# A change to a kernel

A Trainium2 kernel in raw Bass for eight cores. Each change is traced through the code before it is run; then its result is given, and at the end why.

## The inputs

From the reference program:

~~~python
D_MODEL = 2048
BATCH = 4
SEQ = 2048
DEPTH = 1
D_MIX = D_MODEL
ATTN_WIDTH = D_MIX // 2
GMLP_WIDTH = D_MIX - ATTN_WIDTH
ATTN_HEAD_DIM = 128
N_ATTN_HEADS = ATTN_WIDTH // ATTN_HEAD_DIM
DIFF_HALF = ATTN_HEAD_DIM // 2
ROPE_DIM = DIFF_HALF // 4
ROPE_THETA = 500000.0
N_GMLP_HEADS = 8
GMLP_HEAD_DIM = GMLP_WIDTH // N_GMLP_HEADS
CHUNK = 128
Q_BLOCK = 128
QK_WIDTH = N_ATTN_HEADS * 2 * DIFF_HALF
IN_WIDTH = 2 * QK_WIDTH + ATTN_WIDTH + 2 * GMLP_WIDTH
D_FF = 5632
CONV_WIDTH = 3
PLE_DIM = 256
EPS = 1e-6
kernel_name = "hybrid_diffattn_gmlp_convffn_encoder"
def setup_inputs(seed: int = 0) -> dict:
    key = jax.random.key(seed)
    ks = jax.random.split(key, 24)
    f32 = jnp.float32
    nrm = lambda k, shape, s: jax.random.normal(k, shape, f32) * s
    gain = lambda k, shape: 1.0 + 0.05 * jax.random.normal(k, shape, f32)
    L = DEPTH
    x = jax.random.normal(ks[0], (BATCH, SEQ, D_MODEL), f32)
    p = jax.random.normal(ks[1], (DEPTH, BATCH, SEQ, PLE_DIM), f32)
    positions = jnp.broadcast_to(jnp.arange(SEQ, dtype=jnp.int32), (BATCH, SEQ))
    return {
        "x": x,
        "p": p,
        "positions": positions,
        "g_mix": gain(ks[2], (L, D_MODEL)),
        "w_in": nrm(ks[3], (L, D_MODEL, IN_WIDTH), D_MODEL ** -0.5),
        "lambda_q1": nrm(ks[4], (L, DIFF_HALF), 0.1),
        "lambda_k1": nrm(ks[5], (L, DIFF_HALF), 0.1),
        "lambda_q2": nrm(ks[6], (L, DIFF_HALF), 0.1),
        "lambda_k2": nrm(ks[7], (L, DIFF_HALF), 0.1),
        "g_subln": gain(ks[8], (L, ATTN_HEAD_DIM)),
        "gmlp_ln_g": gain(ks[9], (L, GMLP_WIDTH)),
        "gmlp_ln_b": nrm(ks[10], (L, GMLP_WIDTH), 0.02),
        "w_spatial": nrm(ks[11], (L, N_GMLP_HEADS, CHUNK, CHUNK), CHUNK ** -0.5),
        "b_spatial": gain(ks[12], (L, N_GMLP_HEADS, CHUNK)),
        "w_out": nrm(ks[13], (L, D_MIX, D_MODEL), D_MIX ** -0.5),
        "g_ffn": gain(ks[14], (L, D_MODEL)),
        "w_up": nrm(ks[15], (L, D_MODEL, 2 * D_FF), D_MODEL ** -0.5),
        "conv_w": nrm(ks[16], (L, CONV_WIDTH, 2 * D_FF), CONV_WIDTH ** -0.5),
        "conv_b": nrm(ks[17], (L, 2 * D_FF), 0.02),
        "w_down": nrm(ks[18], (L, D_FF, D_MODEL), D_FF ** -0.5),
        "g_ple": gain(ks[19], (L, D_MODEL)),
        "w_ple_gate": nrm(ks[20], (L, D_MODEL, D_MODEL), D_MODEL ** -0.5),
        "w_ple_up": nrm(ks[21], (L, PLE_DIM, D_MODEL), PLE_DIM ** -0.5),
        "g_final": gain(ks[22], (D_MODEL,)),
    }
~~~

## The kernel

This version passes the check below. Parts that the changes do not touch are left out, as marked.

~~~python
import itertools
import math
from contextlib import ExitStack
import numpy as np
import concourse.bass as bass
import concourse.mybir as mybir
from concourse.bass_utils import run_bass_kernel_spmd
F32 = mybir.dt.float32
BF16 = mybir.dt.bfloat16
I32 = mybir.dt.int32
AF = mybir.ActivationFunctionType
ALU = mybir.AluOpType
AX = mybir.AxisListType
D = 2048
S = 2048
NOWN = 1024
DFF = 5632
EPS = 1e-6
TWO_PI = 2.0 * math.pi
NB = 342
BLK = ((0, 342), (342, 342), (684, 342))
NT = 1026
GROUPS = ((0, 15), (15, 15), (30, 14))
OJ = list(range(8, 16)) + list(range(8))
class Sig:
    def __init__(self, sem, known):
        self.sem, self.known, self.n, self.value = sem, known, 0, {}
    def mark(self, key=None, by=1):
        self.n += by
        if key is not None:
            assert key not in self.value, key
            self.value[key] = self.n
        return self.sem, by
    def at(self, key):
        return self.sem, 1 if self.known is None else self.known[key]
def build_nc():
    known = build(None)[1]
    return build(known)[0]
def build(known):
    nc = bass.Bass("TRN2", target_bir_lowering=False, dynamic_dma_scratch_size=4096)
    def din(name, shape, dt=F32):
        return nc.dram_tensor(name, list(shape), dt, kind="ExternalInput").ap()
# ... lines 43 to 67 left out
    y_d = nc.dram_tensor("y", [16, 128, NOWN], F32, kind="ExternalOutput").ap()
    TOTAL = 225000 // 4
    with ExitStack() as es:
        big = es.enter_context(nc.sbuf_tensor("big", [128, TOTAL], F32))
        ps = es.enter_context(nc.psum_tensor("ps", [128, 8, 512], F32))
        sigs = {}
        def sig(name):
            s = Sig(es.enter_context(nc.semaphore(name)), None if known is None else known["sig"][name])
            sigs[name] = s
            return s
        top = [0]
        def carve(nbytes):
            o = top[0]
            top[0] += (nbytes + 31) // 32 * 32
            assert top[0] <= TOTAL * 4, top[0]
            return o
# ... lines 84 to 107 left out
        ZW = carve(6 * 4096)
        ZT = carve(2 * 4128)
        ZR = carve(4128)
        ZRO = carve(4128)
        ZS = carve(3 * 2080)
        onesf = V(carve(512), F32, 128)
        onesb = V(carve(256), BF16, 128)
# ... lines 115 to 126 left out
        ZQ = carve(1376)
# ... lines 128 to 136 left out
        XS = [V(o, F32, 1024) for o in [Z4 + i * 4096 for i in range(4)] + [Z5 + i * 4096 for i in range(4)]]
        SQ = [V(Z6 + i * 4096, F32, 1024) for i in range(2)]
        ACC = [V(Z6 + 8192 + i * 4096, F32, 1024) for i in range(2)]
        TC = V(ZT, F32, 1032)
        TS = V(ZT + 4128, F32, 1032)
        rown = V(ZR, F32, 1032)
        roth = V(ZRO, F32, 1024)
        KS = [V(ZS + i * 2080, BF16, 1040) for i in range(3)]
        KB = [V(ZS + i * 1040, BF16, 512) for i in range(6)]
        RT = [V(Z6 + 8256 + i * 2048, F32, 512) for i in range(4)]
        TO = [V(Z4 + i * 4096, F32, 1024) for i in range(2)]
# ... lines 148 to 156 left out
        SPT = [ut[0][:, 0:512], ut[1][:, 0:512]]
# ... lines 158 to 160 left out
        RQ = [V(ZRO + 640, F32, 342), V(ZRO + 2016, F32, 342)]
        ZH = [Z1 + 4104 * j + 2736 for j in range(8)]
        Pb = [V(o, BF16, 2, NB) for o in [ZT + i * 1368 for i in range(6)] + ZH[0:5] + [ZS + 4104]]
        NP = len(Pb)
        XO = V(ZS, F32, 2, NB)
        OO = V(ZS + 2736, F32, NB)
        qz = [V(o, BF16, 2, NB) for o in (ZRO + 2052, carve(1376))]
        RM = V(ZR + 2 * 1368, F32, NB)
        LA = V(ZR, F32, 2, NB)
        RP = [V(ZRO + i * 684, BF16, NB) for i in range(3)]
        SP3 = [V(o, BF16, NB) for o in (ZH[5], ZH[5] + 684, ZH[6])]
        RS = V(ZH[7], F32, NB)
        hsq = V(ZQ, F32, NB)
        h = V(Z1, F32, 16, NT)
        ZE = Z1 + 65664
# ... lines 176 to 191 left out
        def b3(ap):
            return ap[:, 0:3 * NB].rearrange("p (a b) -> p a b", a=3)
        def h2(j):
            return h[:, j, 0:1024].rearrange("p (a b) -> p a b", a=2)
        WK, WV, WKR, WQ, WO, WFF = 0, 6, 14, 28, 40, 88
# ... lines 197 to 208 left out
        WUP, WDN = {}, {}
# ... lines 210 to 217 left out
        WG = len(wsrc)
        wsrc += [wg_d[t] for t in range(16)]
        NWT = len(wsrc)
        MID = (0, 6, 1, 2, 7, 3, 4, 8, 5, 0, 9, 6, 1, 10, 2, 7, 11, 3, 4, 12, 8, 5, 0, 9, 6)
        def wslot(n):
            if n < 60:
                return n % 6
            if n < 85:
                return MID[n - 60]
            return (n - 84) % 6 if n < WG + 6 else n - WG
        WOFF = [ZW + i * 4096 for i in range(6)] + [Z3 + i * 4096 for i in range(8)] + [Z4 + 20480 + i * 4096 for i in range(2)]
        def wt(n, a=16, b=128):
            return V(WOFF[wslot(n)], BF16, a, b)
# ... lines 231 to 244 left out
        pe_s = sig("pe_scores")
        pe_o = sig("pe_attention_sums")
        pe_w = sig("pe_output_projection")
        pe_u = sig("pe_up")
# ... lines 249 to 270 left out
        def used(n, s, key):
            w_done[n] = (s, key)
        XB = ((xgb, 0, roth, 8), (xgb, 1, roth, 12), (xga, 0, rown, 0), (xga, 1, rown, 4))
        x_src = [xo_d[bk, i] for bk in range(2) for i in range(8)] + [xa_d[bk, i] for bk in range(2) for i in range(8)]
        x_src += [xh_d[i] for i in range(2)]
        MORE = {0: (0, 1, 2, 3), 2: (4,), 3: (5,), 4: (6,), 5: (7,)}
        SQN = [(b, i) for b in range(4) for i in range(1, 8)]
        VBANK = (6, 7, 0, 1, 2, 3)
        TB = ((0, 1, 2), (3, 4, 5))
        units = [(b, hh) for b in range(3) for hh in range(8)]
        TABLE = ["pos", "ang"] + [s + str(i) for i in range(2) for s in "ABCDEFGH"]
        side = [("halo", 0), ("halo", 1)] + [(s, 0) for s in TABLE] + [("norm", 0)] + [(s, 1) for s in TABLE]
        def side_steps(n):
            a = sum(1 + (i + 1) % 2 for i in range(n))
            return side[a:] if n == 31 else side[a:a + 1 + (n + 1) % 2]
        def placed(dst, src, r0, c, x0, n):
            d0 = 64 * c + r0
            return dst[d0:d0 + 8, :, x0:x0 + n], src[64 * c:64 * c + 64, 0:n]
        def vbank_before(n, b):
            return max((m for m in range(n) if VBANK[m % 6] == b), default=None)
        NSTEP = 32 * 24
        LAG = 4
        def behind(s):
            u, hs = s // 32, s % 32
            if hs == 4 and u >= 2:
                return [("sub", u - 2)]
            if hs in (14, 15) and u >= 1:
                return [("row", u - 1, hs - 14)]
            return []
        ring = [i for s in range(NSTEP) for i in [("e", s)] + behind(s)]
        ring += [("sub", 22), ("row", 23, 0), ("row", 23, 1), ("sub", 23)]
        ring_bank = {item: i % 4 for i, item in enumerate(ring)}
        ring_before = {item: ring[i - 4] for i, item in enumerate(ring) if i >= 4}
        assert ring_bank["sub", 22] == 0
        SPATIAL = {24: 0, 8 * 32 + 8: 15}
        SPATIAL.update({32 * u + 8 + 16 * i: 2 * u - 1 + i for u in range(1, 8) for i in range(2)})
        SPATIAL_HALO = 8 * 32 + 20
        FILL = (0, 0, 0, 1, 1, 1, 2, 1, 1, 1, 2, 1, 1, 1, 2, 1)
        proj = [(b, j, n) for b in range(2) for j in range(16) for n in range(16)]
        fills = {}
        at_ = 0
        for s_ in range(9 * 32 + 6, NSTEP + 3):
            n = FILL[(s_ - 3) % 16]
            fills[s_] = proj[at_:at_ + n]
            at_ += n
        assert at_ % 16 == 0 and at_ + 32 == len(proj), at_
        rest = [proj[at_:at_ + 16], proj[at_ + 16:at_ + 32]]
        flush = {}
        ready = []
        for s_ in range(NSTEP + LAG):
            ready += [(b, j) for b, j, n in fills.get(s_, ()) if n == 15]
            if s_ < NSTEP and s_ % 32 in (6, 22) and ready:
                flush[s_] = ready.pop(0)
        flush_end = ready + [(b, j) for r in rest for b, j, n in r if n == 15]
        def obank(b, j):
            return 4 if (b, j) == (1, 15) else 7
        LB = (5, 6, 7, 4, 0, 1)
        DB = ((6, 7), (0, 1), (2, 3), (4, 5))
# ... lines 329 to 334 left out
        GB = ((0, 384), (384, 384), (768, 256))
        POOL_LAST = (34, 38, 42, 45)
        def tensor_program(pe):
            def mm(out, lhsT, rhs, start, stop):
                return pe.matmul(out, lhsT=lhsT, rhs=rhs, start=start, stop=stop)
            def weight(n):
                pe.wait_ge(*w_in[wslot(n)].at(n))
            def key_tile(t, blk, b):
# ... lines 343 to 346 left out
                for kc in range(16):
                    if t == 2 and kc % 2 == 0:
                        pe.wait_ge(*a_x.at(("copy", blk, kc // 2)))
                    elif t == 2:
                        pe.wait_ge(*p_x.at(8 * blk + kc // 2))
                    m = mm(ps[:, b, :], wt(w)[:, kc, :], xg[:, kc, c0:c0 + 512], kc == 0, kc == 15)
                m.then_inc(*pe_k.mark(("k", t, blk)))
                if blk == 3:
                    used(w, pe_k, ("k", t, blk))
            def norm_sums(key, acc, n, tiles, b):
                mm(ps[:, b, 0:n], onesf, acc[:, 0:n], True, True).then_inc(*pe_k.mark(("row", key)))
                for t in range(tiles):
                    m = mm(ps[:, b + 1, t:t + 1], acc[:, t * 128:(t + 1) * 128], onesf[:, 0:1], True, True)
                m.then_inc(*pe_k.mark(("col", key)))
            for blk in range(4):
# ... lines 362 to 372 left out
            def value_bank(n):
                b = VBANK[n % 6]
                m = vbank_before(n, b)
                if m is not None:
                    pe.wait_ge(*a_x.at(("v", m)))
                elif b < 6:
                    pe.wait_ge(*d_x.at(("rest", b + 2, 3)))
                else:
                    pe.wait_ge(*d_x.at(("col", 3)))
                return b
            def value_mm(n, b, kc, half):
                i = n % 16
                xg, t = (xgb, i) if i < 8 else (xga, i - 8)
                return mm(ps[:, b, :], xg[:, kc, t * 128:(t + 1) * 128], wt(WV + 4 * half + kc // 4, 4, 512)[:, kc % 4, :], kc == 0, kc == 15)
            def value_side(n):
                if ("norm", 0) in side_steps(n):
                    pe.wait_ge(*d_x.at(("rest", 7, 3)))
                    pe.wait_ge(*d_x.at("halo_fold"))
                    norm_sums("halo", ACC[1], 2, 1, 4)
# ... lines 392 to 431 left out
            def own_tile(w, t, name):
                weight(w)
                for bi, (x0, n) in enumerate(BLK):
                    for kc in range(16):
                        m = mm(ps[:, TB[t % 2][bi], 0:n], wt(w)[:, kc, :], xga[:, kc, x0:x0 + n], kc == 0, kc == 15)
                m.then_inc(*pe_g.mark((name, t)))
                used(w, pe_g, (name, t))
            pe.wait_ge(*d_x.at(("halo_x", 1)))
            def gate_rows(t):
                if t >= 2:
                    pe.wait_ge(*d_g.at(("u", t - 2)))
                else:
                    pe.wait_ge(*d_x.at(("cos", 3 - t)))
                own_tile((16, 24)[t // 4] + t % 4, t, "u")
            def gate_values(half):
                w = (20, 36)[half]
                for t in range(9):
# ... lines 449 to 454 left out
                    for kc in range(16):
                        if t == 0 and kc % 4 == 0:
                            weight(w + kc // 4)
                        m = mm(ps[:, b, :], xga[:, kc, t * 128:(t + 1) * 128], wt(w + kc // 4, 4, 512)[:, kc % 4, :], kc == 0, kc == 15)
                    m.then_inc(*pe_g.mark(("v", n)))
                    if n == 9:
                        pe.wait_ge(*d_g.at(("q", 7)))
                        pe.wait_ge(*c_in["wsT"].at(0))
                        for i in range(2):
                            mm(ps[:, 4 + i, :], onesb, wsTb[:, 4 * i:4 * i + 4, :].rearrange("p a b -> p (a b)"), True, True).then_inc(
                                *pe_g.mark(("wsum", i)))
                for sx in range(4):
                    used(w + sx, pe_g, ("v", 9 * half + 8))
            for t in range(4):
                gate_rows(t)
# ... lines 470 to 483 left out
            def ring_free(item):
                before = ring_before.get(item)
                if before is None:
                    pe.wait_ge(*d_g.at(("q", 6 if ring_bank[item] < 3 else 7)))
                elif before[0] == "e":
                    pe.wait_ge(*a_e.at(before[1]))
                elif before[0] == "row":
                    pe.wait_ge(*a_n.at(("ln",) + before[1:]))
                else:
                    pe.wait_ge(*a_n.at(("rm_ln", before[1])))
            def scores(s):
                (b, hh), kt, c = units[s // 32], s % 32 // 2, s % 2
                if s % 32 == 0:
                    pe.wait_ge(*d_n.at(("qz", s // 32)))
                if s == 0:
                    for i in range(6):
                        pe.wait_ge(*kb_out[i].at("all"))
                ring_free(("e", s))
                mm(ps[:, ring_bank["e", s], 0:NB], kT[:, hh, kt * 128:(kt + 1) * 128], qz[s // 32 % 2][:, c, :], True, True).then_inc(*pe_s.mark(s))
            def weighted(s):
                (b, hh), kt, c, u = units[s // 32], s % 32 // 2, s % 2, s // 32
                pe.wait_ge(*a_e.at(s))
                if kt == 0 and u:
                    pe.wait_ge(*d_n.at(("xo", u - 1, c)))
                elif kt == 0:
                    pe.wait_ge(*d_g.at(("bias", 7)))
                m = mm(ps[:, 4 + c, 0:NB], Vt[:, kt, hh * 128:(hh + 1) * 128], Pb[s // 2 % NP][:, c, :], kt == 0, kt == 15)
                if kt == 15:
                    m.then_inc(*pe_o.mark(("o", u, c)))
            def row_sums(u, half):
                if half == 0:
                    if u:
                        pe.wait_ge(*d_n.at(("s3", u - 1)))
                    else:
                        pe.wait_ge(*a_g.at(("v", 16)))
                for w in range(16):
                    g = w % 4
                    m = mm(ps[32 * g:32 * g + 32, 6, 0:NB], onesb[:, 0:32], Pb[(16 * u + 8 * half + w // 2) % NP][:, w % 2, :],
                           half == 0 and w < 4, half == 1 and w >= 12)
                m.then_inc(*pe_o.mark(("sum", 2 * u + half)))
            bank7 = [(a_g, ("v", 17))]
            def spatial(n):
                grp, hh = n // 8, n % 8
                pe.wait_ge(*bank7[0][0].at(bank7[0][1]))
                if n == 0:
                    pe.wait_ge(*d_g.at(("vn", 8)))
                for i in range(4):
                    m = mm(ps[:, 7, i * 128:(i + 1) * 128], gel[:, 4 * grp + i, hh * 128:(hh + 1) * 128], wsTb[:, hh, :], True, True)
                m.then_inc(*pe_o.mark(("sp", n)))
                bank7[0] = (d_m, ("sp", n))
            def spatial_halo():
                pe.wait_ge(*bank7[0][0].at(bank7[0][1]))
                for hh in range(8):
                    m = mm(ps[:, 7, 2 * hh:2 * hh + 2], gel[:, 8, hh * 128:(hh + 1) * 128], wsTb[:, hh, 0:2], True, True)
                m.then_inc(*pe_o.mark("sp_halo"))
                bank7[0] = (d_m, "sp_halo")
            def sub_norm(u):
                ring_free(("sub", u))
                pe.wait_ge(*d_n.at(("sq3", u)))
                for n in range(3):
                    m = mm(ps[:, ring_bank["sub", u], 0:NB], onesb, SP3[n], n == 0, n == 2)
                m.then_inc(*pe_o.mark(("sub", u)))
            def row_sum(u, c):
                ring_free(("row", u, c))
                if u == 0:
                    pe.wait_ge(*c_in["sel"].at(0))
                pe.wait_ge(*d_n.at(("s3", u)))
                mm(ps[:, ring_bank["row", u, c], 0:NB], selw[:, c, :], RP[2], True, True).then_inc(*pe_o.mark(("row", u, c)))
            def project(b, j, n):
                kc = (n + 8) % 16
# ... lines 554 to 564 left out
                src = mixA if kc < 8 else mixG
                m = mm(ps[:, bk, 0:NB], wt(w)[:, kc, :], src[:, kc % 8, b * NB:(b + 1) * NB], n == 0, n == 15)
                if n == 15:
                    m.then_inc(*pe_w.mark((b, j)))
# ... lines 569 to 571 left out
            for s in range(NSTEP + LAG):
                u, hs = s // 32, s % 32
                if s < NSTEP:
                    scores(s)
                for b, j, n in fills.get(s, ()):
                    project(b, j, n)
                if s in SPATIAL:
                    spatial(SPATIAL[s])
                if s == SPATIAL_HALO:
                    spatial_halo()
                sa = s - LAG
                if sa >= 0 and sa % 32 not in (0, 1):
                    if sa % 32 in (2, 3):
                        weighted(sa - sa % 32 + 2 * (sa % 32 - 2))
                        weighted(sa - sa % 32 + 2 * (sa % 32 - 2) + 1)
                    else:
                        weighted(sa)
                if hs == 19:
                    row_sums(u, 0)
                if s >= 32 and hs == 4 or s == NSTEP + LAG - 1:
                    row_sums((s - 4) // 32 - (s < NSTEP), 1)
                for item in behind(s):
                    if item[0] == "sub":
                        sub_norm(item[1])
                    else:
                        row_sum(item[1], item[2])
            def last_tile(m_, n0, n1):
                w = WO + 32 + m_
                bk = LB[m_ % 6]
                if n0 == 0:
                    weight(w)
                    if m_ == 0:
                        pe.wait_ge(*d_n.at(("xo", 23, 1)))
                    elif m_ == 1:
                        pe.wait_ge(*d_n.at(("s3", 23)))
                    elif m_ in (2, 3):
# ... lines 608 to 614 left out
                for n in range(n0, n1):
# ... lines 616 to 620 left out
                    src = mixA if kc < 8 else mixG
                    m = mm(ps[:, bk, 0:NB], wt(w)[:, kc, :], src[:, kc % 8, 2 * NB:NT], n == 0, n == 15)
                if n1 == 16:
                    m.then_inc(*pe_w.mark((2, m_)))
# ... lines 625 to 641 left out
            def up_tile(f, w):
# ... lines 643 to 660 left out
                if f == 0:
                    for b in range(3):
# ... lines 663 to 665 left out
                        elif b == 2:
                            pe.wait_ge(*d_f.at(("ss", 0)))
                        mm(ps[:, 6 + b % 2, 0:NB], onesf, acc, True, True).then_inc(*pe_u.mark(("ss", b)))
            f = 0
            dn = 0
# ... lines 671 to 707 left out
            def norm_sum(bk, again, b):
                c0, n = GB[bk]
                mm(ps[:, b, 0:n], onesf, hac3[:, c0:c0 + n], True, True).then_inc(*pe_p.mark(("ss", bk, again)))
            for bk, (c0, n) in enumerate(GB):
                for j in range(16):
# ... lines 713 to 722 left out
                    if j == 3 and bk > 0:
                        pe.wait_ge(*d_p.at(("b", g - 4)))
                        pe.wait_ge(*p_g.at(("sum", bk - 1, 15)))
                        norm_sum(bk - 1, 1, 7)
                    for kc in range(16):
# ... lines 728 to 751 left out
            pe.wait_ge(*d_p.at(("a", 44)))
            pe.wait_ge(*p_g.at(("sum", 2, 13)))
            mm(ps[:, 0, 0:n], onesf, hac3[:, c0:c0 + n], True, False)
            pe.wait_ge(*a_p.at(("sq", 46)))
            mm(ps[:, 0, 0:n], onesf, sqc[0][:, 0:n], False, False)
            pe.wait_ge(*a_p.at(("sq", 47)))
            mm(ps[:, 0, 0:n], onesf, sqc[1][:, 0:n], False, True).then_inc(*pe_p.mark("last"))
        def scalar_program(ac):
            def act(out, in_, func, **kw):
                return ac.activation(out=out, in_=in_, func=func, **kw)
# ... lines 762 to 779 left out
            def norm(key, dst, n, tile, tiles):
                ac.wait_ge(*d_x.at(("row", key)))
                act(dst, dst, AF.Ln).then_inc(*a_x.mark(("row_ln", key)))
                ac.wait_ge(*a_x.at(("row_ln", key)))
                act(dst, dst, AF.Exp, scale=-0.5).then_inc(*a_x.mark(("row", key)))
                tok = rtok[:, tile:tile + tiles]
                ac.wait_ge(*d_x.at(("col", key)))
                act(tok, tok, AF.Ln).then_inc(*a_x.mark(("col_ln", key)))
                ac.wait_ge(*a_x.at(("col_ln", key)))
                act(tok, tok, AF.Exp, scale=-0.5).then_inc(*a_x.mark(("col", key)))
# ... lines 790 to 806 left out
            def value_side(n):
                for what, which in side_steps(n):
                    if what == "halo":
                        ac.wait_ge(*x_in[which].at(32 + which))
                        ac.wait_ge(*d_x.at(("add",) + SQN[26 + which]))
                        act(SQ[which], XS[which], AF.Square).then_inc(*a_x.mark(("sq", "halo", which)))
                    elif what == "norm":
                        norm("halo", rown[:, 1024:1026], 2, 16, 1)
                    elif what[0] == "G":
                        tab = ((TO, (TC, TS))[which][int(what[1])])[:, 0:(1024, NT)[which]]
                        ac.wait_ge(*d_t.at((which, "F" + what[1])))
                        act(tab, angk[:, 0:(1024, NT)[which]], AF.Sin).then_inc(*a_t.mark((which, what)))
            for n in range(32):
                i = n % 16
                T = 8 + i if i < 8 else i - 8
# ... lines 822 to 825 left out
                if n == 0:
                    ac.wait_ge(*d_x.at("lam"))
                half = n // 16
                act(Vt[:, T, half * 512:(half + 1) * 512], ps[:, VBANK[n % 6], :], AF.Copy, scale=rtok[:, T:T + 1]).then_inc(
                    *a_x.mark(("v", n)))
                value_side(n)
            def gate_values(half):
                for t in range(9):
                    n = 9 * half + t
                    T = t if t < 8 else 16
                    ac.wait_ge(*pe_g.at(("v", n)))
                    if n == 8:
                        ac.wait_ge(*a_x.at(("col", "halo")))
                    act(gel[:, t, half * 512:(half + 1) * 512], ps[:, 6 + n % 2, :], AF.Gelu, scale=rtok[:, T:T + 1]).then_inc(
                        *a_g.mark(("v", n)))
            def gate_rows(t):
                ac.wait_ge(*d_g.at(("u", t)))
                act(uT[:, t, 0:NT], ut[t % 2][:, 0:NT], AF.Gelu).then_inc(*a_g.mark(("u", t)))
# ... lines 844 to 853 left out
            def gate_rstd():
                ac.wait_ge(*d_g.at("mr"))
                act(mr, mr, AF.Ln).then_inc(*a_g.mark("mr_ln"))
                ac.wait_ge(*a_g.at("mr_ln"))
                act(mr, mr, AF.Exp, scale=-0.5).then_inc(*a_g.mark("mr"))
            def row_log(u, c):
                ac.wait_ge(*pe_o.at(("row", u, c)))
                if u:
                    ac.wait_ge(*d_n.at(("o", u - 1)))
                else:
                    ac.wait_ge(*d_g.at(("q", 7)))
                act(LA[:, c, :], ps[:, ring_bank["row", u, c], 0:NB], AF.Ln).then_inc(*a_n.mark(("ln", u, c)))
            def row_inverse(u):
                ac.wait_ge(*a_n.at(("ln", u, 1)))
                act(LA, LA, AF.Exp, scale=-1.0).then_inc(*a_n.mark(("inv", u)))
            def sub_log(u):
                if u == 0:
                    ac.wait_ge(*d_c.at("ones"))
                ac.wait_ge(*pe_o.at(("sub", u)))
                act(RM, ps[:, ring_bank["sub", u], 0:NB], AF.Ln, scale=1.0 / 128, bias=epsc).then_inc(*a_n.mark(("rm_ln", u)))
            def sub_rstd(u):
                ac.wait_ge(*a_n.at(("rm_ln", u)))
                act(RM, RM, AF.Exp, scale=-0.5).then_inc(*a_n.mark(("rm", u)))
            hsq_last = [None]
            def square(b, j):
                hd = h[:, j, b * NB:(b + 1) * NB]
                ac.wait_ge(*d_h.at((b, j)))
                if j == 0:
                    act(hacc[:, b * NB:(b + 1) * NB], hd, AF.Square).then_inc(*a_h.mark(("sq", b, j)))
                else:
                    if hsq_last[0]:
                        ac.wait_ge(*d_h.at(("sq",) + hsq_last[0]))
                    act(hsq, hd, AF.Square).then_inc(*a_h.mark(("sq", b, j)))
                    hsq_last[0] = (b, j)
            for s in range(NSTEP):
                u, hs, k = s // 32, s % 32, s // 2
                ac.wait_ge(*pe_s.at(s))
                if s % 2 == 0 and k >= NP and k % 8 == NP % 8:
                    ac.wait_ge(*pe_o.at(("sum", (k - NP) // 8)))
                elif s == 22:
                    ac.wait_ge(*ks_out[1].at(("q", 7)))
                    ac.wait_ge(*ks_out[2].at(("q", 5)))
                act(Pb[k % NP][:, s % 2, :], ps[:, ring_bank["e", s], 0:NB], AF.Exp, scale=0.125).then_inc(*a_e.mark(s))
                if s == 7:
                    gate_rstd()
                for item in behind(s):
                    if item[0] == "sub":
                        sub_log(item[1])
                    else:
                        row_log(item[1], item[2])
                if u >= 2 and hs == 6:
                    sub_rstd(u - 2)
                if u >= 1 and hs == 16:
                    row_inverse(u - 1)
                if s in flush:
# ... lines 909 to 914 left out
            def mlp_rows(j):
                ac.wait_ge(*d_h.at((1, j)))
                act(hg[:, j, 0:2 * NB], h[:, j, 0:2 * NB], AF.Copy, scale=gcols[:, 1, j:j + 1]).then_inc(*a_h.mark(("hg0", j)))
# ... lines 918 to 972 left out
            def final_rstd(bk, again):
                c0, n = GB[bk]
                r = rffn[:, c0:c0 + n]
                ac.wait_ge(*d_p.at(("rstd", bk, again)))
                act(r, r, AF.Ln).then_inc(*a_p.mark(("rstd_ln", bk, again)))
                ac.wait_ge(*a_p.at(("rstd_ln", bk, again)))
                act(r, r, AF.Exp, scale=-0.5).then_inc(*a_p.mark(("rstd", bk, again)))
            def finish(g):
# ... lines 981 to 990 left out
                else:
                    if j >= 3:
                        ac.wait_ge(*p_g.at(("sum", bk, j - 2)))
                    elif bk:
                        ac.wait_ge(*p_g.at(("sum", bk - 1, 16 - j)))
                    act(sqc[j % 2][:, 0:n], hd, AF.Square).then_inc(*a_p.mark(("sq", g)))
                ac.wait_ge(*a_p.at(("sq", g)))
# ... lines 998 to 1018 left out
        def vector_program(ve):
            def tt(out, a, b, op):
                return ve.tensor_tensor(out=out, in0=a, in1=b, op=op)
            def stt(out, a, s, b, op0, op1):
                return ve.scalar_tensor_tensor(out=out, in0=a, scalar=s, in1=b, op0=op0, op1=op1)
            def ts(out, a, s, op):
                return ve.tensor_scalar(out=out, in0=a, scalar1=s, scalar2=None, op0=op)
            def ts2(out, a, s1, s2, op0, op1):
                return ve.tensor_scalar(out=out, in0=a, scalar1=s1, scalar2=s2, op0=op0, op1=op1)
            def copy(out, a):
                return ve.tensor_copy(out=out, in_=a)
            ve.memset(onesf, 1.0).then_inc(*d_c.mark())
            ve.memset(onesb, 1.0).then_inc(*d_c.mark())
            ve.memset(epsc, EPS).then_inc(*d_c.mark("ones"))
            ve.memset(dummy, 1.0).then_inc(*d_p.mark("dummy"))
            def piece(blk, i):
                a = ACC[blk % 2]
                if i == 0:
                    return
                ve.wait_ge(*a_x.at(("sq", blk, i)))
                if i > 1:
                    ve.wait_ge(*d_x.at(("add", blk, i - 1)))
                tt(a, a, SQ[SQN.index((blk, i)) % 2], ALU.add).then_inc(*d_x.mark(("add", blk, i)))
                if i == 7:
                    ve.wait_ge(*d_x.at(("add", blk, 7)))
                    tt(a[:, 0:512], a[:, 0:512], a[:, 512:1024], ALU.add).then_inc(*d_x.mark(("fold", blk)))
            def norm(key, dst, n, tile, tiles, b):
                ve.wait_ge(*pe_k.at(("row", key)))
                ts2(dst, ps[:, b, 0:n], 1.0 / D, EPS, ALU.mult, ALU.add).then_inc(*d_x.mark(("row", key)))
                ve.wait_ge(*pe_k.at(("col", key)))
                ts2(rtok[:, tile:tile + tiles], ps[:, b + 1, 0:tiles], 1.0 / D, EPS, ALU.mult, ALU.add).then_inc(*d_x.mark(("col", key)))
            kb_last = {}
            kb_n = [0]
            def k_slot():
                i = kb_n[0] % 6
                if kb_n[0] >= 6:
                    ve.wait_ge(*kb_out[i].at(kb_n[0] - 6))
                kb_n[0] += 1
                return i
# ... lines 1058 to 1179 left out
            def gate_rows(t):
                b = TB[t % 2][0]
                ve.wait_ge(*pe_g.at(("u", t)))
                if t >= 2:
                    ve.wait_ge(*a_g.at(("u", t - 2)))
                tt(b3(ut[t % 2]), ps[:, b:b + 3, 0:NB], b3(rown), ALU.mult).then_inc(*d_g.mark(("u", t)))
            def gate_stats(n):
                half, t = n // 9, n % 9
                ve.wait_ge(*a_g.at(("v", n)))
                ve.bn_stats(out=bnst[:, t, half, :], in_=gel[:, t, half * 512:(half + 1) * 512]).then_inc(*d_g.mark(("stats", n)))
                if half == 1:
                    ve.wait_ge(*d_g.at(("stats", n)))
                    ve.bn_aggr(out=bnmv[:, t, :], in_=bnst[:, t, :, :].rearrange("p a b -> p (a b)")).then_inc(*d_g.mark(("mean", t)))
# ... lines 1193 to 1214 left out
            def query_pad(u):
                b, hh = units[u]
                if u >= 2:
                    ve.wait_ge(*pe_s.at(32 * (u - 1) - 1))
                if u == 0:
                    for t in (5, 6, 7):
                        ve.wait_ge(*ks_out[(2, 0, 1)[t - 5]].at(("q", t)))
                if u < 2:
                    ve.wait_ge(*d_g.at(("zero", u)))
                for c in range(2):
                    copy(qz[u % 2][64 * c:64 * c + 64, c, :], qT[64 * c:64 * c + 64, hh, b * NB:(b + 1) * NB]).then_inc(
                        *d_n.mark(("qz", u) if c else None))
# ... lines 1227 to 1242 left out
                    ve.wait_ge(*pe_g.at(("wsum", hh // 4)))
                stt(biash[:, hh, :], ps[:, 4 + hh // 4, hh % 4 * 128:hh % 4 * 128 + 128], lncols[:, 1, hh:hh + 1], biash[:, hh, :],
                    ALU.mult, ALU.add).then_inc(*d_g.mark(("bias", hh)))
            for n in range(10, 16):
                gate_stats(n)
            query_pad(0)
            for n in range(16, 18):
                gate_stats(n)
            ve.wait_ge(*d_g.at(("mean", 8)))
            ts(mr, bnmv[:, :, 1], EPS, ALU.add).then_inc(*d_g.mark("mr"))
            ve.wait_ge(*a_g.at("mr"))
            for i in range(9):
                ts2(gel[:, i, :], gel[:, i, :], bnmv[:, i, 0:1], mr[:, i:i + 1], ALU.subtract, ALU.mult).then_inc(*d_g.mark(("vn", i)))
            def split_rows(u):
                src = ps[:, 6, 0:NB]
                ve.wait_ge(*pe_o.at(("sum", 2 * u + 1)))
                if u:
                    ve.wait_ge(*pe_o.at(("row", u - 1, 1)))
                else:
                    ve.wait_ge(*c_in["planes"].at(0))
                copy(RP[0], src).then_inc(*d_n.mark(("s3a", u)))
                ve.wait_ge(*d_n.at(("s3a", u)))
                stt(RS, RP[0], planes[:, 0:1], src, ALU.mult, ALU.add).then_inc(*d_n.mark(("s3b", u)))
                ve.wait_ge(*d_n.at(("s3b", u)))
                copy(RP[1], RS).then_inc(*d_n.mark(("s3c", u)))
                ve.wait_ge(*d_n.at(("s3c", u)))
                stt(RP[2], RP[1], planes[:, 1:2], RS, ALU.mult, ALU.add).then_inc(*d_n.mark(("s3", u)))
            def spatial(n):
                grp, hh = n // 8, n % 8
                sx = SPT[n % 2]
                ve.wait_ge(*pe_o.at(("sp", n)))
                if n >= 2:
                    ve.wait_ge(*d_m.at(("mix", n - 2)))
                else:
                    ve.wait_ge(*d_g.at("rot_s"))
                stt(sx.rearrange("p (a b) -> p a b", a=4), ps[:, 7, :].rearrange("p (a b) -> p a b", a=4), lncols[:, 0, hh:hh + 1],
                    biash[:, hh, :].unsqueeze(1).broadcast_to([128, 4, 128]), ALU.mult, ALU.add).then_inc(*d_m.mark(("sp", n)))
                dst = mixG[:, hh, grp * 512:(grp + 1) * 512]
                ve.wait_ge(*d_m.at(("sp", n)))
                tt(dst, dst, sx, ALU.mult).then_inc(*d_m.mark(("mix", n)))
            def spatial_halo():
                hx = ut[0][:, 0:16].rearrange("p (a b) -> p a b", a=8)
                ve.wait_ge(*pe_o.at("sp_halo"))
                ve.wait_ge(*d_m.at(("mix", 14)))
                tt(hx, ps[:, 7, 0:16].rearrange("p (a b) -> p a b", a=8), lncols[:, 0, :].unsqueeze(2).broadcast_to([128, 8, 2]), ALU.mult).then_inc(
                    *d_m.mark("halo_scale"))
                ve.wait_ge(*d_m.at("halo_scale"))
                tt(hx, hx, biash[:, :, 0:2], ALU.add).then_inc(*d_m.mark("halo_bias"))
                ve.wait_ge(*d_m.at("halo_bias"))
                tt(mixG[:, :, 1024:1026], mixG[:, :, 1024:1026], hx, ALU.mult).then_inc(*d_m.mark("sp_halo"))
            def take_sums(u, c):
                ve.wait_ge(*pe_o.at(("o", u, c)))
                if u and c == 0:
                    ve.wait_ge(*d_n.at(("o", u - 1)))
                copy(XO[:, c, :], ps[:, 4 + c, 0:NB]).then_inc(*d_n.mark(("xo", u, c)))
            def project(b, j):
                hd = h[:, j, b * NB:(b + 1) * NB]
                ve.wait_ge(*pe_w.at((b, j)))
                if b == 0 and j % 2 == 0:
                    ve.wait_ge(*h_in[j // 2].at("first"))
                tt(hd, hd, ps[:, obank(b, j), 0:NB], ALU.add).then_inc(*d_h.mark((b, j)))
            def add_square(b, j):
                ha = hacc[:, b * NB:(b + 1) * NB]
                if j:
                    ve.wait_ge(*a_h.at(("sq", b, j)))
                    if j > 1:
                        ve.wait_ge(*d_h.at(("sq", b, j - 1)))
                    tt(ha, ha, hsq, ALU.add).then_inc(*d_h.mark(("sq", b, j)))
            def combine(u):
                ve.wait_ge(*a_n.at(("inv", u)))
                ve.wait_ge(*d_n.at(("xo", u, 1)))
                tt(OO, XO[:, 0, :], LA[:, 0, :], ALU.mult).then_inc(*d_n.mark())
                stt(LA[:, 1, :], XO[:, 1, :], neglam, LA[:, 1, :], ALU.mult, ALU.mult).then_inc(*d_n.mark(("o2", u)))
                ve.wait_ge(*d_n.at(("o2", u)))
                tt(OO, OO, LA[:, 1, :], ALU.add).then_inc(*d_n.mark(("o", u)))
                ve.wait_ge(*d_n.at(("o", u)))
                tt(RM, OO, OO, ALU.mult).then_inc(*d_n.mark(("oo", u)))
            def split_square(u):
                ve.wait_ge(*d_n.at(("oo", u)))
                if u:
                    ve.wait_ge(*pe_o.at(("sub", u - 1)))
                copy(SP3[0], RM).then_inc(*d_n.mark(("sq3a", u)))
                ve.wait_ge(*d_n.at(("sq3a", u)))
                tt(RS, RM, SP3[0], ALU.subtract).then_inc(*d_n.mark(("sq3b", u)))
                ve.wait_ge(*d_n.at(("sq3b", u)))
                copy(SP3[1], RS).then_inc(*d_n.mark(("sq3c", u)))
                ve.wait_ge(*d_n.at(("sq3c", u)))
                tt(SP3[2], RS, SP3[1], ALU.subtract).then_inc(*d_n.mark(("sq3", u)))
            def mixer_rows(u):
                b, hh = units[u]
                ve.wait_ge(*a_n.at(("rm", u)))
                stt(mixA[:, hh, b * NB:(b + 1) * NB], OO, gsubc, RM, ALU.mult, ALU.mult).then_inc(*d_n.mark(("out", u)))
                ve.wait_ge(*d_n.at(("out", u)))
# ... lines 1336 to 1369 left out
            for j in OJ[5:7]:
                ve.wait_ge(*d_h.at((1, j)))
                ve.wait_ge(*pe_o.at(("o", 23, 1)))
                ts(hg[:, j, 0:2 * NB], h[:, j, 0:2 * NB], gcols[:, 1, j:j + 1], ALU.mult).then_inc(*d_h.mark(("hg", j)))
            mixer_rows(23)
            for b, j in flush_end:
                add_square(b, j)
            def late_add(m_):
                ve.wait_ge(*a_h.at(("late", m_)))
                if m_ > 1:
                    ve.wait_ge(*d_h.at(("late", m_ - 1)))
                tt(hacc2, hacc2, hq[OJ[m_] % 2], ALU.add).then_inc(*d_h.mark(("late", m_) if m_ < 15 else "sums"))
# ... lines 1382 to 1434 left out
            def final_scale(bk, again, b):
                c0, n = GB[bk]
                ts2(rffn[:, c0:c0 + n], ps[:, b, 0:n], 1.0 / D, EPS, ALU.mult, ALU.add).then_inc(*d_p.mark(("rstd", bk, again)))
            fin = []
            def store_ready(g):
                bk, j = g // 16, g % 16
                c0, n = GB[bk]
                hd = h[:, j, c0:c0 + n]
                ve.wait_ge(*a_p.at(("rstd", bk, 1)))
                ve.wait_ge(*a_p.at(("scaled", g)))
                tt(hd, hd, rffn[:, c0:c0 + n], ALU.mult).then_inc(*d_p.mark(("y", g)))
# ... lines 1446 to 1484 left out
        def gpsimd_program(pl):
            def weight(n):
                src, s = wsrc[n], wslot(n)
                before = max((m for m in range(n) if wslot(m) == s), default=None)
                if s >= 6 and 60 <= n < 85 and before is None:
                    pl.wait_ge(*pe_s.at(32 * (11 + s) - 1))
                elif n >= WG + 6:
                    pl.wait_ge(*pe_d.at(47))
                elif before is not None and known is not None:
                    name, value = known["done"][before]
                    pl.wait_ge(sigs[name].sem, value)
                dst = V(WOFF[s], BF16, 2048) if len(src.shape) == 2 else V(WOFF[s], BF16, src.shape[1], 128)
                pl.dma_start(out=dst, in_=src).then_inc(*w_in[s].mark(n, 16))
            def piece(blk, i):
                p = 8 * blk + i
                xg, bk = XB[blk][0], XB[blk][1]
                pl.wait_ge(*x_in[p % 8].at(p))
                if p == 0:
                    pl.wait_ge(*c_in["gcols"].at(0))
                k1 = 2 * i + 1
                pl.tensor_scalar(out=xg[:, k1, bk * 512:bk * 512 + 512], in0=XS[p % 8][:, 512:1024], scalar1=gcols[:, 0, k1:k1 + 1], scalar2=None,
                                 op0=ALU.mult).then_inc(*p_x.mark(p))
            weight(0)
            for i in range(8):
                piece(0, i)
                if i in (2, 4, 5, 6, 7):
                    weight((2, 4, 5, 6, 7).index(i) + 1)
            for blk in range(1, 4):
                for i in range(8):
                    piece(blk, i)
            for n in range(6, 12):
                weight(n)
            pl.dma_start(out=wsTb, in_=wsT_d).then_inc(*c_in["wsT"].mark(0, 16))
            pl.dma_start(out=selw, in_=sel_d).then_inc(*c_in["sel"].mark(0, 16))
            for n in range(12, 94):
                weight(n)
            pl.wait_ge(*pe_o.at(("sum", 47)))
            for i in range(2):
                pl.memset(hf[i][:, 0:1], 0.0).then_inc(*p_f.mark("zero" if i else None))
            for n in range(94, WUP[34] + 8):
                weight(n)
            pl.wait_ge(*pe_d.at(31))
            pl.dma_start(out=pTb, in_=pT_d).then_inc(*c_in["pT"].mark(0, 16))
            pl.dma_start(out=wpu, in_=wpu_d).then_inc(*c_in["wpu"].mark(0, 16))
            for n in range(WUP[34] + 8, NWT):
                weight(n)
            for g in range(46):
                bk, j = g // 16, g % 16
                c0, n = GB[bk]
                if j:
                    total = hac3[:, c0:c0 + n]
                    pl.wait_ge(*a_p.at(("sq", g)))
                    if j > 1:
                        pl.wait_ge(*p_g.at(("sum", bk, j - 1)))
                    pl.tensor_tensor(out=total, in0=total, in1=sqc[j % 2][:, 0:n], op=ALU.add).then_inc(*p_g.mark(("sum", bk, j)))
            c0, n = GB[2]
            for g in POOL_LAST:
                hd = h[:, g % 16, c0:c0 + n]
                pl.wait_ge(*a_p.at(("rstd", 2, 1)))
                pl.wait_ge(*a_p.at(("scaled", g)))
                pl.wait_ge(*d_p.at(("h", g)))
                pl.tensor_tensor(out=hd, in0=hd, in1=rffn[:, c0:c0 + n], op=ALU.mult).then_inc(*p_g.mark(("y", g)))
        def sync_program(sp):
            def const(name, out, in_):
                sp.dma_start(out=out, in_=in_).then_inc(*c_in[name].mark(0, 16))
            def x_piece(p):
                if p >= 8:
                    sp.wait_ge(*a_x.at(("sq", (p - 8) // 8, (p - 8) % 8)))
                    sp.wait_ge(*p_x.at(p - 8))
                if p < 34:
                    sp.dma_start(out=XS[p % 8], in_=x_src[p]).then_inc(*x_in[p % 8].mark(p, 16))
            kb_n = [0]
            def move_keys(r0, blk, key):
                i = kb_n[0] % 6
                col = (1024 if blk < 2 else 0) + XB[blk][1] * 512
                sp.wait_ge(*d_x.at(key))
                for c in range(2):
                    dst, src = placed(kT, KB[i], r0, c, col, 512)
                    sp.dma_start(out=dst, in_=src).then_inc(*kb_out[i].mark(kb_n[0] if c else None, 16))
                kb_n[0] += 1
                if kb_n[0] > 26:
                    kb_out[i].mark("all", 0)
# ... lines 1567 to 1597 left out
            def move_queries(s, r0, t):
                for c in range(2):
                    dst, src = placed(qT, KS[s], r0, c, 0, NT)
                    sp.dma_start(out=dst, in_=src).then_inc(*ks_out[s].mark(("q", t) if c else None, 16))
# ... lines 1602 to 1607 left out
            def residual_first(i):
                sp.dma_start(out=h[:, 2 * i:2 * i + 2, 0:512], in_=src_h[0][i]).then_inc(*h_in[i].mark(None, 16))
                sp.dma_start(out=h[:, 2 * i:2 * i + 2, 512:684], in_=src_h[1][i][:, :, 0:172]).then_inc(*h_in[i].mark("first", 16))
            def residual_last(i):
                sp.wait_ge(*h_in[i].at("first"))
                sp.dma_start(out=h[:, 2 * i:2 * i + 2, 684:1024], in_=src_h[1][i][:, :, 172:512]).then_inc(*h_in[i].mark("last", 16))
            def residual_halo(i):
                src = xh_d[i].rearrange("p (a b) -> p a b", a=8)[:, :, 0:2]
                sp.dma_start(out=h[:, 8 * i:8 * i + 8, 1024:1026], in_=src).then_inc(*hh_in[i].mark("tail", 16))
            for u in range(1, 17):
                if 5 <= u <= 8:
                    continue
                sp.wait_ge(*a_e.at(32 * u + 12))
                if u <= 4:
                    residual_first(u - 1)
                elif u <= 12:
                    if u == 9:
                        sp.wait_ge(*d_m.at("sp_halo"))
                    residual_first(u - 5)
                else:
                    residual_last(u - 9)
            residual_halo(1)
            sp.wait_ge(*pe_o.at(("sum", 47)))
            residual_last(0)
            residual_last(1)
            sp.wait_ge(*pe_o.at(("sub", 23)))
            residual_last(2)
            residual_last(3)
            residual_halo(0)
            for g in list(range(32)) + list(range(32, 48, 2)):
                bk, j = g // 16, g % 16
                c0, n = GB[bk]
                sp.wait_ge(*(p_g if g in POOL_LAST else d_p).at(("y", g)))
                sp.dma_start(out=y_d[j, :, c0:c0 + n], in_=h[:, j, c0:c0 + n]).then_inc(*y_out[j % 4].mark(g, 16))
            for i in range(4):
                sp.wait_ge(*y_out[i].at(44 + i if i % 2 == 0 else 28 + i))
            for i in range(2):
                sp.wait_ge(*y_tail[i].at(45 + 2 * i))
        with nc.Block() as block:
            @block.tensor
            def _(eng):
                tensor_program(eng)
            @block.scalar
            def _(eng):
                scalar_program(eng)
            @block.vector
            def _(eng):
                vector_program(eng)
            @block.gpsimd
            def _(eng):
                gpsimd_program(eng)
            @block.sync
            def _(eng):
                sync_program(eng)
        done = {n: (next(m for m in sigs if sigs[m] is s), s.value[key]) for n, (s, key) in w_done.items()}
    return nc, {"sig": {n: s.value for n, s in sigs.items()}, "done": done}
def make_in_maps(inp):
    x = np.asarray(inp["x"], np.float32)
# ... lines 1666 to 1681 left out
    invf = np.tile(np.repeat((500000.0 ** (-np.arange(0, 16, 2, dtype=np.float32) / 16)).astype(np.float32), 8), 2).reshape(128, 1)
    def ftiles(w):
        n = w.shape[1] // 128
        return ca(w.reshape(16, 128, n, 128).transpose(2, 1, 0, 3).reshape(n, 128, 2048))
    def ttiles(w):
        return ca(w.reshape(4, 4, 128, 2, 512).transpose(3, 0, 2, 1, 4).reshape(2, 4, 128, 2048))
# ... lines 1688 to 1699 left out
    def xpieces(t, n):
        k = 1024 // n
        f = t.T.reshape(16 // k, k, 128, t.shape[0] // n, n)
        return ca(f.transpose(3, 0, 2, 1, 4).reshape(t.shape[0] // n, 16 // k, 128, 1024))
# ... lines 1704 to 1721 left out
def assemble(results):
    out = np.empty((4, S, D), np.float32)
    for c in range(8):
        b, hf = c // 2, c % 2
        y = np.asarray(results[c]["y"], np.float32).reshape(D, NOWN).T
        if hf == 0:
            out[b, :NOWN] = y
        else:
            out[b, NOWN:] = y[::-1]
    return out
def kernel(**inputs):
    nc = build_nc()
    maps = make_in_maps(inputs)
    res = run_bass_kernel_spmd(nc, maps, core_ids=list(range(8)))
    return assemble(res.results)
~~~

## The check

Each version is built for the chip and then run in the instruction-level simulator with its race detector on. The run must end, and the outputs must be finite and agree with the reference within bounds. A version can fail by a data race, a semaphore race, a deadlock, NaN or inf, wrong values, a read of memory that it has not written, or a refusal by the build. The simulator fills memory that was never written with NaN and refuses most reads of bytes that still belong to an earlier tile.

## Change 1, to the kernel above

~~~diff
--- before.py
+++ after.py
@@ -305,6 +305,8 @@
         SPATIAL = {24: 0, 8 * 32 + 8: 15}
         SPATIAL.update({32 * u + 8 + 16 * i: 2 * u - 1 + i for u in range(1, 8) for i in range(2)})
         SPATIAL_HALO = 8 * 32 + 20
+        def bursts(u):
+            return 4 if u < 9 else 8
         FILL = (0, 0, 0, 1, 1, 1, 2, 1, 1, 1, 2, 1, 1, 1, 2, 1)
         proj = [(b, j, n) for b in range(2) for j in range(16) for n in range(16)]
         fills = {}
@@ -510,17 +512,16 @@
                 m = mm(ps[:, 4 + c, 0:NB], Vt[:, kt, hh * 128:(hh + 1) * 128], Pb[s // 2 % NP][:, c, :], kt == 0, kt == 15)
                 if kt == 15:
                     m.then_inc(*pe_o.mark(("o", u, c)))
-            def row_sums(u, half):
-                if half == 0:
+            def row_sums(u, k0, k1):
+                if k0 == 0:
                     if u:
                         pe.wait_ge(*d_n.at(("s3", u - 1)))
                     else:
                         pe.wait_ge(*a_g.at(("v", 16)))
-                for w in range(16):
+                for w in range(2 * k0, 2 * k1):
                     g = w % 4
-                    m = mm(ps[32 * g:32 * g + 32, 6, 0:NB], onesb[:, 0:32], Pb[(16 * u + 8 * half + w // 2) % NP][:, w % 2, :],
-                           half == 0 and w < 4, half == 1 and w >= 12)
-                m.then_inc(*pe_o.mark(("sum", 2 * u + half)))
+                    m = mm(ps[32 * g:32 * g + 32, 6, 0:NB], onesb[:, 0:32], Pb[(16 * u + w // 2) % NP][:, w % 2, :], w < 4, w >= 28)
+                m.then_inc(*pe_o.mark(("sum", 16 * u + k1 - 1)))
             bank7 = [(a_g, ("v", 17))]
             def spatial(n):
                 grp, hh = n // 8, n % 8
@@ -586,10 +587,12 @@
                         weighted(sa - sa % 32 + 2 * (sa % 32 - 2) + 1)
                     else:
                         weighted(sa)
-                if hs == 19:
-                    row_sums(u, 0)
+                done = (hs - 3) // 2
+                if s < NSTEP and hs in (11, 19, 27) and done % bursts(u) == 0:
+                    row_sums(u, done - bursts(u), done)
                 if s >= 32 and hs == 4 or s == NSTEP + LAG - 1:
-                    row_sums((s - 4) // 32 - (s < NSTEP), 1)
+                    v = (s - 4) // 32 - (s < NSTEP)
+                    row_sums(v, 16 - bursts(v), 16)
                 for item in behind(s):
                     if item[0] == "sub":
                         sub_norm(item[1])
@@ -888,8 +891,8 @@
             for s in range(NSTEP):
                 u, hs, k = s // 32, s % 32, s // 2
                 ac.wait_ge(*pe_s.at(s))
-                if s % 2 == 0 and k >= NP and k % 8 == NP % 8:
-                    ac.wait_ge(*pe_o.at(("sum", (k - NP) // 8)))
+                if s % 2 == 0 and k >= NP and (k - NP) % bursts((k - NP) // 16) == 0:
+                    ac.wait_ge(*pe_o.at(("sum", k - NP + bursts((k - NP) // 16) - 1)))
                 elif s == 22:
                     ac.wait_ge(*ks_out[1].at(("q", 7)))
                     ac.wait_ge(*ks_out[2].at(("q", 5)))
@@ -1255,7 +1258,7 @@
                 ts2(gel[:, i, :], gel[:, i, :], bnmv[:, i, 0:1], mr[:, i:i + 1], ALU.subtract, ALU.mult).then_inc(*d_g.mark(("vn", i)))
             def split_rows(u):
                 src = ps[:, 6, 0:NB]
-                ve.wait_ge(*pe_o.at(("sum", 2 * u + 1)))
+                ve.wait_ge(*pe_o.at(("sum", 16 * u + 15)))
                 if u:
                     ve.wait_ge(*pe_o.at(("row", u - 1, 1)))
                 else:
@@ -1518,7 +1521,7 @@
             pl.dma_start(out=selw, in_=sel_d).then_inc(*c_in["sel"].mark(0, 16))
             for n in range(12, 94):
                 weight(n)
-            pl.wait_ge(*pe_o.at(("sum", 47)))
+            pl.wait_ge(*pe_o.at(("sum", 383)))
             for i in range(2):
                 pl.memset(hf[i][:, 0:1], 0.0).then_inc(*p_f.mark("zero" if i else None))
             for n in range(94, WUP[34] + 8):
@@ -1627,7 +1630,7 @@
                 else:
                     residual_last(u - 9)
             residual_halo(1)
-            sp.wait_ge(*pe_o.at(("sum", 47)))
+            sp.wait_ge(*pe_o.at(("sum", 383)))
             residual_last(0)
             residual_last(1)
             sp.wait_ge(*pe_o.at(("sub", 23)))
~~~

### Trace

1. The hunks, in order.
   - `bursts(u)`: new helper in `build`, 4 for u < 9, else 8.
   - `row_sums(u, k0, k1)`: TensorE, PSUM bank 6, reads `Pb` slots. The `pe_o` key changes from `2*u+half` to `16*u+k1-1`, and the start/stop flags become w < 4 and w >= 28.
   - Call sites in the TensorE step loop: hs 11, 19, 27, then the next unit's hs 4 (or step 771).
   - ScalarE exp loop: the guard on reusing a `Pb` slot.
   - `split_rows`: key `16*u+15`.
   - GpSimd and sync: key 47 becomes 383.

2. Names. `bursts` is defined in `build` ahead of both programs that call it, so the closures find it. `done` is assigned in the body of `tensor_program`, so it is local there. The `done` dictionary of `build` is a separate name built later. `v` is local too. This closes at once.

3. Which bursts are issued, for u = 0 (`bursts` = 4).
   - hs 11: `done = 4`, 4 % 4 == 0, `row_sums(0,0,4)`, w 0..7, key 3.
   - hs 19: `row_sums(0,4,8)`, key 7. hs 27: `row_sums(0,8,12)`, key 11.
   - s = 36: `v = 32//32 - 1 = 0`, `row_sums(0,12,16)`, w 24..31, key 15.
   - u = 9 (`bursts` = 8): hs 11 gives 4 % 8 = 4, nothing. hs 19 gives (0,8), key 151. hs 27 gives 12 % 8 = 4, nothing. s = 324 gives (8,16), key 159.
   - u = 8 ends at s = 292 with `v = 8` and (12,16), key 143.
   - u = 23: hs 19 gives key 375. At s = 771 `v = 767//32 = 23`, (8,16), key 383.
   - Steps 768..771 are excluded from the hs test by `s < NSTEP`. Every k of every unit is summed once, and no key repeats, so `mark`'s assertion holds.

4. Are the `Pb` values written before the burst reads them? At hs 11, `sa` is at hs 7. `weighted(sa)` runs earlier in the same step with `pe.wait_ge(*a_e.at(s))` for hs 7, the second half of k = 3. The burst reads k 0..3. At hs 19 the wait covers hs 15 (k = 7), at hs 27 it covers hs 23 (k = 11), and by the next unit's hs 4 the step at hs 3 has waited for hs 31 (k = 15). At s = 771 `weighted(767)` precedes the call. All increments of `a_e` come from ScalarE, a strict FIFO queue, so the last wait covers the earlier exps.

5. Slot reuse. `NP` = 6 + 5 + 1 = 12. Exp k overwrites the slot of k - 12. Could it run ahead of a burst?
   - k = 12 (s = 24): k - 12 = 0, waits on key 3, covering k 0..3. Exps 13..15 overwrite 1..3, still covered.
   - k = 16 waits on key 7, k = 20 on key 11, k = 24 on key 15.
   - At the change of size: k = 152 has 140 // 16 = 8 and 140 % 4 = 0, waiting on 143. k = 156 has 144 // 16 = 9 and 144 % 8 = 0, waiting on 151. k = 160 has 148 % 8 = 4, no wait, already covered by 151. k = 164 waits on 159.
   - Last trip: k = 380 has 368 % 8 = 0, waiting on 375; k = 381..383 overwrite 369..371, covered by 375.
   Every key asked for is one produced in step 3, so `known` has it.

6. Does that wait also cover the `weighted` matmuls that read the same slot? The matmuls for the burst's pairs are issued before it: hs 11 comes after `weighted` of hs 7, including the deferred first four at hs 6 and 7. The Trainium skill's TensorE page states that MATMULs start and complete in program order, so the increment on the burst's last matmul follows them. The slot is free.

7. The `elif s == 22` branch: k = 11, and `k >= NP` is false, so the `ks_out` waits still execute.

8. Accumulation in bank 6. w 0..3 set start once in each of the four 32-partition groups, w 4..27 set neither flag, w 28..31 stop. With the PSUM page's rule that `first_mm` clears the bits of bank × quadrant, could another start clear a running sum? Scores, sub and row use banks 0..3, `weighted` banks 4 and 5, spatial and project bank 7 (4 for the last tile). None starts a group in bank 6 between a unit's first and last burst. Splitting in four leaves the sum whole.

9. Bank 6 against the VectorE reader. The next unit's first burst now comes at hs 11. It still carries `pe.wait_ge(*d_n.at(("s3", u - 1)))`. `s3` is the last step of `split_rows(u-1)`, whose reads of `ps[:, 6, ...]` are in `s3a` and `s3b`, both waited for on the way. The reader waits on `16*u+15`, the last burst for either size. No overlap of TensorE writes with VectorE reads is possible.

10. Does moving that wait from hs 19 to hs 11 make a cycle? `split_rows(u-1)` needs key `16*(u-1)+15`, issued at hs 4 of unit u, and `("row", u-2, 1)`, issued at hs 15 of unit u-1. Both are earlier on TensorE. The VectorE main loop's order is left out, so work ahead of `split_rows(u-1)` must be bounded another way. `row_sum(u-1, 0)` at hs 14 already waits for `("s3", u-1)`, so nothing ahead of it on VectorE can require TensorE work beyond hs 14. Between the wait at hs 11 and the one at hs 14 in units u < 9, TensorE signals only the burst's own key `16*u+3` and `pe_s` for steps 12..14. `weighted` there has kt below 15, fills start at s = 294, and spatials sit at hs 8, 20 and 24. The VectorE function shown waiting on `pe_s` is `query_pad`, for the end of a unit, index `32*(u-1)-1`. ScalarE's `rm` for u - 2 comes at its step 6. No printed wait that `split_rows(u-1)` depends on falls in the new gap. Units 9 and up keep hs 19.

11. Unit 0: the burst at s = 11 waits on `a_g ("v", 16)`. ScalarE's `gate_rstd` after its step 7 waits on `d_g "mr"`, which follows `gate_stats` up to n = 17 in VectorE order, so `("v", 16)` and `("v", 17)` stand before that point on ScalarE and depend on `gate_values` matmuls issued ahead of the score loop. Bank 6 was last read by v 16, so this wait also frees the bank. It closes.

12. The reverse direction: could an exp stall TensorE for ever? Exp at s = 24 needs step 11, s = 32 needs step 19, s = 40 needs step 27, s = 48 needs step 36. `ring_free` lets TensorE run only about four items ahead, and each needed burst lies 12 or 13 steps back, so it never depends on the waiting exp. With bursts of 8 the distances are the old 5 and 4 steps: s = 312 needs step 307, s = 328 needs step 324. Step 324 waits for exps no later than about 320, which are before 328. No cycle.

13. End-of-attention keys. `16*23+15 = 383` is what `split_rows(23)` also uses. GpSimd's memset of `hf` and sync's `residual_last(0)` wait on it, so the `Pb` slots in `ZT` and `ZH` are done with. Key 47 still exists now (u = 2), so an unchanged reader of `("sum", 47)` would wait too early; the printed readers are all converted, and the left-out lines cannot be checked for one.

14. `pe_o` gains 2 × 9 = 18 increments, all from TensorE in program order. Each wait value names one increment, so no semaphore race arises.

15. Weighing: the riskiest new access is exp k = 12 at s = 24 overwriting `Pb[0]`. It is closed by the wait on key 3, issued at step 11 behind `weighted(7)`. The earlier `s3` wait is closed by steps 9 and 10. No fault was found; the residual doubt is the VectorE loop order and a stray old key in unseen lines. The forecast is a pass.

Verdict before the run: it passes the check (chance of passing: 94 in 100).

### Result

The version passed the check.

## Why change 1 passed

A near version deadlocked:

~~~text
DeadlockException: Deadlock detected!
simulate(): machine quiescent with 5 timeline(s) still parked — deadlock:
  Core 0: ACT waits for PE, PE waits for ACT.
  Core 0: ACT is stuck at I-15647 (EventSemaphore, just before kernel.py:764): pe_attention_sums (Sem166) is 97 and must be >= 100. PE I-4208 (Matmult, kernel.py:341) would add 1, but comes 37 instructions after I-4171, where PE is stuck; 90 more instructions would add to it.
[cut]
~~~

From that version to this one:

~~~diff
--- before.py
+++ after.py
@@ -307,5 +307,5 @@
         SPATIAL_HALO = 8 * 32 + 20
         def bursts(u):
-            return 4 if u < 9 else 16
+            return 4 if u < 9 else 8
         FILL = (0, 0, 0, 1, 1, 1, 2, 1, 1, 1, 2, 1, 1, 1, 2, 1)
         proj = [(b, j, n) for b in range(2) for j in range(16) for n in range(16)]
~~~

The riskiest place is the loop between exp and burst: an exp that reuses a `Pb` slot waits for a burst, and TensorE reaches that burst only through `ring_free`, which waits for exps. `NP` is 12, so a burst must be issued before TensorE needs the exp that waits on it. The line that keeps this right is `return 4 if u < 9 else 8`.

With 8, exp 312 (k = 156) waits on key 151, issued at step 307, whose scores wait through `ring_free` for `("ln", 8, 1)`, the log that ScalarE takes right after exp 303. Exp 328 waits on key 159, issued at step 324, whose scores need only exp 320.

With 16, unit 9 has a single burst, key 159, at step 324, and exp 312 waits on it. `scores(316)` waits through `ring_free` for exp 312, so TensorE cannot reach step 324. The counts fit the message. Ahead of that burst stand 36 bursts, 17 spatial signals, 18 rows, 8 subs and 20 `("o", ...)` signals, 99 in all, so key 159 is value 100. Without the two `o` signals of unit 9, due at steps 322 and 323, the semaphore holds 97. The message's 97 and 100 are these values. The rule comes from the code, confirmed by the message.

The trace in hindsight. The forecast was right. Step 12 decided it: it compared each reusing exp with the step of its burst, at the change of size too, and its distances recount (13, 13, 13 and 12 steps, then 5 and 4). Step 5 supplied the matching keys.

Step 10 leaned on the left-out VectorE loop, bounded by the `("s3", u-1)` wait of `row_sum`. Step 11 leaned on the partly printed `gate_values`, and step 13 could not see unprinted readers of key 47. The pass shows no deadlock from the moved wait under the simulator and no failure from a stray old key there; the chip is not run.

To carry over. When the signals that free a ring of slots are grouped differently, find for each reusing write the step that issues its freeing signal, and check that the issuing engine can reach that step without the write that waits on it.
